# A change to a kernel

A Trainium2 kernel in raw Bass. Each change is traced through the code before it is run; then its result is given, and at the end why.

## The inputs

From the reference program:

~~~python
D_MODEL = 2048
BATCH = 1
SEQ = 256
DEPTH = 1
CHUNK = 64
Q_BLOCK = 128
ROPE_THETA = 10000.0
EPS = 1e-6
DA_HEADS = 8
DA_HEAD_DIM = 128
DA_V_DIM = 2 * DA_HEAD_DIM
DA_QK_WIDTH = DA_HEADS * 2 * DA_HEAD_DIM
DA_WIDTH = DA_HEADS * DA_V_DIM
RW_HEAD_DIM = 64
RW_HEADS = D_MODEL // RW_HEAD_DIM
RW_WIDTH = RW_HEADS * RW_HEAD_DIM
RW_DECAY_RANK = max(32, int(round(math.sqrt(D_MODEL) * 1.8 / 32)) * 32)
RW_AAA_RANK = max(32, int(round(math.sqrt(D_MODEL) * 1.8 / 32)) * 32)
RW_GATE_RANK = max(32, int(round(0.6 * D_MODEL ** 0.8 / 32)) * 32)
RW_GN_EPS = 1e-5 * RW_HEAD_DIM
RW_TOTAL = 3 * RW_WIDTH + RW_DECAY_RANK + RW_AAA_RANK + RW_GATE_RANK
D_FF = -(-8 * D_MODEL // (3 * 256)) * 256
OFF_DA_Q = 0
OFF_DA_K = OFF_DA_Q + DA_QK_WIDTH
OFF_DA_V = OFF_DA_K + DA_QK_WIDTH
OFF_RW = OFF_DA_V + DA_WIDTH
OFF_GATE = OFF_RW + RW_TOTAL
N_IN = OFF_GATE + 2 * D_MODEL
HEAD_DIM = 64
S5_CH = D_MODEL // 4
S5_GROUP = 16
S5_NG = S5_CH // S5_GROUP
S5_P = 64
NSA_KV = 4
def setup_inputs(seed=0):
    out = dict(first_inputs(seed))
    for name, value in second_inputs(seed + 1).items():
        if name != "x":
            out[name + "_2"] = value
    return out
def setup_inputs(seed=0):
    import zlib
    import numpy as np
    out = dict(_drawn_inputs(seed))
    spreads = {}
    factors = {'b_gate': 8.0,
     'rw_w_up': 4.356,
     'rw_k_k': 8.106,
     'rw_ln_b': 8.0,
     's5_lambda_re_2': 64.0,
     's5_lambda_im_2': 64.0,
     's5_log_dt_2': 64.0,
     's5_b_re_2': 64.0,
     's5_b_im_2': 64.0,
     's5_c_re_2': 64.0,
     's5_c_im_2': 64.0,
     's5_b_glu_2': 64.0,
     'nsa_cmp_pos_2': 35.389,
     'rel_bias_2': 6.234,
     'ffn_conv_b_2': 34.545,
     'ln_g_2': 8.275,
     'ln_b_2': 8.452}
    for name, (base, spread) in spreads.items():
        noise = np.random.default_rng([zlib.crc32(name.encode()), seed]).standard_normal(out[name].shape)
        drawn = base * np.exp(spread * noise) if base else spread * noise
        out[name] = __import__('jax').numpy.asarray(drawn.astype(out[name].dtype))
    for name, factor in factors.items():
        out[name] = (out[name] * factor).astype(out[name].dtype)
    return out
~~~

## The kernel

This version passes the check below. Parts that the changes do not touch are left out, as marked.

~~~python
import math
from contextlib import ExitStack
import numpy as np
import concourse.bass as bass
from concourse import mybir
F32 = mybir.dt.float32
ALU = mybir.AluOpType
ACT = mybir.ActivationFunctionType
AX = mybir.AxisListType
P = 128
D = 2048
T = 256
# ... lines 13 to 15 left out
DA_HEADS = 8
# ... lines 17 to 29 left out
NEG = -1e30
# ... lines 31 to 48 left out
        self.slot, self.bank, self.store = slot, bank, store
# ... lines 50 to 66 left out
    out, at, loads, ready, bank, store = {}, {}, [], [], 0, 0
# ... lines 68 to 83 left out
        at[name, u] = (here, bank, store)
# ... lines 85 to 89 left out
PLAN, UNIT_AT, LOADS, READY, N_SLOTS, N_STORED = plan()
# ... lines 91 to 114 left out
def constants():
# ... lines 116 to 136 left out
    s, t = (i % 64)[:, None], np.arange(64)[None, :]
    put("gram_mask", np.concatenate([s < t, s <= t], 1))
    q, k = i[:, None], i[None, :]
    diag = np.where(k // 64 <= q // 64, 0.0, NEG)
    put("chunk_mask", np.concatenate([np.zeros((P, P)), diag, diag], 1))
    put("later", i[:, None] > i[None, :])
    kk, qq = i[:, None], np.arange(T)[None, :]
    put("past_mask", np.concatenate([kk < qq, (kk < qq)[:, 0:P]], 1))
    return c
N_BUCKETS, MAX_DIST = 32, 1024
NSA_CONSTS = [("onehot_cmp", 8 * P), ("onehot_rows", T), ("cmp_add", 30), ("cmp_mul", 30),
              ("tab", 16), ("w2", 128), ("pos", 32), ("flip", P)]
NSA_AT, _at = {}, 0
for _n, _w in NSA_CONSTS:
    NSA_AT[_n] = (_at, _at + _w)
    _at += _w
NSA_CONST_W = _at
def bucket(dist):
    n = np.maximum(dist, 0)
    exact = N_BUCKETS // 2
    nf = np.maximum(n, 1).astype(np.float32)
    large = exact + (np.log(nf / np.float32(exact)) / np.float32(math.log(MAX_DIST / exact))
                     * np.float32(N_BUCKETS - exact)).astype(np.int32)
    return np.where(n < exact, n, np.minimum(large, N_BUCKETS - 1))
def nsa_constants(c):
    def put(name, value):
        a, b = NSA_AT[name]
        c[:value.shape[0], a:b] = value
    q = np.arange(T).reshape(2, 1, P)
    end = 16 * np.arange(15).reshape(1, 15, 1) + 31
    hot = (bucket(q - end)[None] == np.arange(N_BUCKETS)[:, None, None, None]).reshape(N_BUCKETS, 30, P)
    packed = np.zeros((4, N_BUCKETS, 8, P), np.float32)
    for u in range(30):
        packed[u % 4, :, u // 4, :] = hot[:, u, :]
    put("onehot_cmp", packed.reshape(P, 8 * P))
    put("onehot_rows", bucket(T - 1 - np.arange(T))[None, :] == np.arange(N_BUCKETS)[:, None])
    seen = (q >= end).transpose(2, 0, 1).reshape(P, 30)
    put("cmp_add", np.where(seen, 0.0, NEG))
    put("cmp_mul", seen)
    put("flip", 8.0 * np.eye(P)[::-1])
def build(nc, t_in, t_out):
    ctx = ExitStack()
    with ctx:
        def sb(name, shape):
            return ctx.enter_context(nc.sbuf_tensor(name, shape, F32))
        def scratch(name, shape):
            return nc.dram_tensor(name, shape, F32).ap()
        sems = {}
        def sem(name):
            if name not in sems:
                sems[name] = ctx.enter_context(nc.semaphore(name))
            return sems[name]
        ring = sb("weight_ring", [P, RING, SLOT])
        xT = sb("xT", [P, DB, T])
        hT = sb("hT", [P, DB, T])
        yT = sb("yT", [P, DB, T])
        ostage = sb("out_stage", [P, RING, 512])
        arena = sb("arena", [P, ARENA])
        consts = sb("consts", [P, CONST_W])
        params = sb("params", [P, 16 * len(NORMS) + MISC_W])
        small = sb("small", [P, 64])
        psg = [ctx.enter_context(nc.psum_tensor(f"product_bank{i}", [P, 512], F32)) for i in range(4)]
        pm = [ctx.enter_context(nc.psum_tensor(f"mixer_bank{i}", [P, 512], F32)) for i in range(4)]
        def const(name):
            a, b = CONST_AT[name]
            return consts[:, a:b]
        def norm_param(name):
            n = NORMS.index(name)
            return params[:, 16 * n:16 * n + 16]
        def misc(name):
            a, b = MISC_AT[name]
            return params[:, 16 * len(NORMS) + a:16 * len(NORMS) + b]
        def carve(*widths, at=0):
            out = []
            for w in widths:
                out.append(arena[:, at:at + w])
                at += w
            assert at <= ARENA, at
            return out
        units = scratch("units", [N_STORED, P, 512])
        keep = scratch("rwkv_keep", [RW_TILES, P, KEEP_W])
        l_units = scratch("l_units", [P, C * C])
        m_units = scratch("m_units", [P, C * C])
        bias_rows = scratch("bias_rows", [16, 384])
        kc_dram = scratch("kc_dram", [4, C, 16])
        weights = t_in["weights"]
        w_ready = [sem(f"weight_slot{s}_ready") for s in range(RING)]
        w_late = [sem(f"weight_slot{s}_second_half") for s in range(RING)]
        w_used = sem("weight_slots_used")
        bank_free = [sem(f"product_bank{s}_free") for s in range(4)]
        stored = [sem(f"out_stage{s}_stored") for s in range(RING)]
        def stream_weights(sp):
            for n, home in enumerate(LOADS):
                if n >= RING:
                    sp.wait_ge(w_used, n - RING + 1)
                if isinstance(home, int):
                    sp.dma_start(ring[:, n % RING, :], weights[home, :, :]).then_inc(w_ready[n % RING], 16)
                else:
                    for half in range(2):
                        q, (a, z) = (home[1] + half) // 3, PAIRS[(home[1] + half) % 3]
                        for row in range(2):
                            to = 2048 * half + 256 * (z - a) * row
                            sp.dma_start(ring[:, n % RING, to:to + 256 * (z - a)],
                                         weights[home[0] + 2 * q + row, :, 256 * a:256 * z])\
                                .then_inc((w_late if half else w_ready)[n % RING], 16)
                if n == UNIT_AT["mem_k", 1][0]:
                    nsa_loads(sp)
        def run(steps):
            for _ in steps:
                pass
        def beside(products_, mixer, every, lead=0):
            for _ in range(lead):
                next(products_, None)
            for n, _ in enumerate(mixer):
                for _ in range(every(n) if callable(every) else every):
                    next(products_, None)
        def weave(products_, mixer, every):
            beside(products_, mixer, every)
            run(products_)
        def chain(*parts):
            for part in parts:
                yield from part
        def groups(eng, st, peel=False):
            def over(body):
                for u in range(st.units):
                    body(0, u)
            return over
        def wait(eng, s, value):
            if not isinstance(value, int) or value > 0:
                eng.wait_ge(s, value)
        def products(pe, name, src, ready=None, count=1, chunks=1, after=None):
            st = PLAN[name]
            if ready and chunks == 1:
                pe.wait_ge(sem(ready), count)
            per_slot = max(1, int(1 / st.slots))
            slots = int(max(1, st.slots))
            def unit(i, j):
                b = (st.bank + j) % 4
                bank = psg[b]
                wait(pe, bank_free[b], i + (st.bank + j) // 4)
                after_sevens(pe, st.bank + j)
                for n in range(slots):
                    q = st.slot + (j // per_slot) * slots + n
                    s = q % RING
                    if j % per_slot == 0:
                        pe.wait_ge(w_ready[s], READY[q][0])
                    cols = 256 * per_slot
                    w = ring[:, s, 0:st.blocks * cols].rearrange("p (k n) -> p k n", n=cols)
                    w = w[:, :, (j % per_slot) * 256:(j % per_slot) * 256 + 256]
                    for half in range(2):
                        for k in range(st.blocks):
                            kk = n * st.blocks + k
                            if chunks > 1 and isinstance(i, int) and i == j == half == 0 and k % (DB // chunks) == 0:
                                pe.wait_ge(sem(ready), count - chunks + 1 + k // (DB // chunks))
                            if st.layout == "T":
                                lhs, rhs = w[:, k, half * P:half * P + P], src[:, kk, :]
                            else:
                                lhs, rhs = src[:, kk, half * P:half * P + P], w[:, k, :]
                            out = bank[:, half * T:half * T + T]
                            first = kk == 0 and (slots == 1 or half == 0)
                            mm = pe.matmul(out, lhs, rhs, start=first, stop=kk == slots * st.blocks - 1,
                                           skip_group_check=slots > 1)
                    if j % per_slot == per_slot - 1:
                        mm.then_inc(w_used, 1)
                if after:
                    after(j)
            groups(pe, st, peel=chunks > 1 or after is not None)(unit)
# ... lines 304 to 310 left out
        def sevens_before(name, count, like=lambda n: True):
# ... lines 312 to 366 left out
        def short_pe(pe, name, src, sums, combined, ready, count, after=None):
# ... lines 368 to 392 left out
        def unit_sevens(pe, name, u, blocks, sums, combined, ready=None, count=0):
            seq = UNIT_AT[name, u][1]
            X, Y = pair_of(name, u)
            if u < 2 and PLAN[name].bank not in SEVENS_END:
                for b in (psg.index(X), psg.index(Y)):
# ... lines 398 to 401 left out
            for g in range(n_groups):
# ... lines 403 to 409 left out
                for n, (bank, at, lhs, rhs) in enumerate([
                        (Y, 2, B11, A11), (Y, 0, s4, A22), (Y, 1, s1, S1),
                        (X, 0, B21, A12), (X, 3, B12, S3), (X, 1, s2, S2), (X, 2, B22, S4)]):
# ... lines 413 to 430 left out
        def recombine_dve(dve, name, u, first, u2, t_u3, left, right):
            pos, seq, _ = UNIT_AT[name, u]
            X, Y = pair_of(name, u)
            halves = lambda v: v.rearrange("p (h t) -> p h t", h=2)
            twice = lambda v: v.unsqueeze(1).to_broadcast([P, 2, P])
            dve.wait_ge(w_used, last_pos(name, u) + 1)
            dve.wait_ge(sem("sevens_first_copied"), sevens_unit(name, u))
            dve.tensor_tensor(u2, X[:, P:2 * P], first, ALU.add)
            dve.tensor_tensor(left[:, 0:P], X[:, 0:P], first, ALU.add)
            dve.drain()
            dve.tensor_tensor(halves(t_u3), halves(X[:, 2 * P:4 * P]), twice(u2), ALU.add)
# ... lines 442 to 445 left out
        def unit_quarters(pe, name, u, src, step=8):
# ... lines 447 to 472 left out
        def store_units(act, name):
            st = PLAN[name]
            def unit(i, j):
# ... lines 476 to 480 left out
                row = i * 4 + (st.store + j)
                act.dma_start(units[bass.ds(row, 1), :, :].rearrange("o p n -> p (o n)") if not isinstance(row, int)
                              else units[row, :, :], ostage[:, o, :]).then_inc(stored[o], 16)
            groups(act, st)(unit)
        def store_unit(act, name, u):
            pos, seq, row = UNIT_AT[name, u]
            b, o = seq % 4, row % RING
            act.wait_ge(w_used, pos + 1)
            wait(act, stored[o], 16 * (row // RING))
            act.activation(ostage[:, o, :], psg[b][:, :], ACT.Copy).then_inc(bank_free[b], 1)
            act.wait_ge(bank_free[b], seq // 4 + 1)
            act.dma_start(units[row, :, :], ostage[:, o, :]).then_inc(stored[o], 16)
# ... lines 493 to 512 left out
        def out_stage_idle(eng, name):
            for row in range(max(0, PLAN[name].store - RING), PLAN[name].store):
                eng.wait_ge(stored[row % RING], 16 * (row // RING + 1))
        def unit_stored(eng, name, u):
            row = UNIT_AT[name, u][2]
            eng.wait_ge(stored[row % RING], 16 * (row // RING + 1))
# ... lines 519 to 538 left out
        def bc_b(v, n=NB):
            return v.unsqueeze(1).to_broadcast([P, n, T])
# ... lines 541 to 547 left out
        def root_act(act, tag, bank, eps_col):
            sq, r = norm_space(tag)
            act.wait_ge(sem("norm_sum"), TURN[tag])
            act.activation(r, bank[:, 0:T], ACT.Sqrt, bias=small[:, eps_col:eps_col + 1]).then_inc(sem("norm_root"), 1)
# ... lines 552 to 582 left out
        def post_norm_act(act, name, gain, first, squares):
            for u in range(PLAN[name].units):
# ... lines 585 to 590 left out
                for n in (2 * u, 2 * u + 1):
                    act.activation(yT[:, n, :], yT[:, n, :], ACT.Identity, scale=norm_param(gain)[:, n:n + 1])
# ... lines 593 to 645 left out
        def ln_act(act, n):
            squares_act(act, f"ln{n}", yT, "ln_centred", NCK * n)
            root_act(act, f"ln{n}", pm[1], 3)
            for c, ck in enumerate(chunks_of):
                act.wait_ge(sem("ln_scaled"), NCK * (n - 1) + c + 1)
                for b in range(ck.start, ck.stop):
                    last = act.activation(xT[:, b, :], yT[:, b, :], ACT.Identity, bias=norm_param(f"ln_b{n - 1}")[:, b:b + 1],
                                          scale=norm_param(f"ln_g{n - 1}")[:, b:b + 1])
# ... lines 654 to 711 left out
        def rw1_dve(dve):
# ... lines 713 to 737 left out
            def tile(b, s):
# ... lines 739 to 782 left out
                m = const("gram_mask").unsqueeze(1).to_broadcast([P, 2, 128])
# ... lines 784 to 798 left out
        def rw1_act(act):
# ... lines 800 to 802 left out
            def keep_tile(i, s):
# ... lines 804 to 806 left out
                row = 2 * i + s
                stored_ = sem(f"rw1_keeps{s}")
                act.dma_start(keep[row, :, :], rw_keep[s]).then_inc(stored_, 16)
                lu = l_units.rearrange("(b u par) (s t) -> b par s u t", u=4, par=2, s=C)
                for par in range(2):
                    src = rw_L[s][64 * par:64 * par + 64, :].rearrange("p (u t) -> p u t", u=4)
                    act.dma_start(lu[row, par, :, :, :], src).then_inc(stored_, 16)
            def tile(i, s):
# ... lines 815 to 818 left out
                act.activation(rw["sg"], pm[3][:, 0:256], ACT.Sigmoid, bias=pcol(s, "w0"))
                act.activation(rw["a"], pm[3][:, 256:512], ACT.Sigmoid, bias=pcol(s, "a0"))
# ... lines 821 to 829 left out
                act.activation(rw["Pex"], rw["cumex"], ACT.Exp)
                act.activation(rw["Pin"], rw["cum"], ACT.Exp)
                act.activation(rw["Pinv"], rw["cum"], ACT.Exp, scale=-1.0).then_inc(sem("rw1_powers"), 1)
# ... lines 833 to 895 left out
        def inv_dve(dve):
            M = inv_M.rearrange("p (s t) -> p s t", s=C)
            dve.wait_ge(sem("inverse_moved"), 16)
            for s in range(1, C - 1):
                w = C - 1 - s
                tmp = inv_tmp[:, 0:s * w].rearrange("p (c t) -> p c t", c=s)
                dve.tensor_tensor(tmp, M[:, 0:s, s:s + 1].to_broadcast([P, s, w]),
                                  M[:, s:s + 1, s + 1:C].to_broadcast([P, s, w]), ALU.mult)
# ... lines 904 to 951 left out
        def rw2_pe(pe):
            def group(n):
                for c in range(NCH):
# ... lines 955 to 960 left out
                    row = lambda q, g, head: kept("rows", g, c, q * P + 64 * head, 64)[tb, :]
# ... lines 962 to 976 left out
                    for g, head in heads:
# ... lines 978 to 980 left out
                        terms.append((par, par, out, kept("GK", g, c, head * 128, 64)[tb, :], row(2, g, head)))
# ... lines 982 to 991 left out
                    for g, head in heads:
                        h, j = 2 * g + head, slice(64 * head, 64 * head + 64)
                        out = pm[3][j, g * 64:g * 64 + 64]
                        pe.matmul(out, row(0, g, head), r2_U[tb, h * 64:h * 64 + 64], start=True, stop=False)
                        mm = pe.matmul(out, row(1, g, head), row(2, g, head), start=False, stop=True)
# ... lines 997 to 1000 left out
                    for g, head in heads:
# ... lines 1002 to 1006 left out
                        terms.append((par, head, out, row(2, g, head), kept("GK", g, c, head * 128 + 64, 64)[tb, :]))
# ... lines 1008 to 1020 left out
        def rw2_act(act):
            def group(n):
# ... lines 1023 to 1038 left out
                for pair in range(GT // 2):
# ... lines 1040 to 1044 left out
                    act.activation(r2_sq, pm[1][:, :], ACT.Sqrt, bias=small[:, 2:3]).then_inc(sem("rw2_root"), 1)
# ... lines 1046 to 1048 left out
        def rw2_dve(dve):
            def group(n):
# ... lines 1051 to 1053 left out
                for c in range(NCH):
# ... lines 1055 to 1062 left out
                    dve.tensor_tensor(S3, S3, r2_PC[:, n % 2, :, c:c + 1].to_broadcast([P, GT, 64]), ALU.mult)\
# ... lines 1064 to 1094 left out
        SB_AT, NSA_AT_HEAD, XA_AT = DA_HEADS, DA_HEADS + 8, DA_HEADS + 8 + 16
# ... lines 1096 to 1112 left out
        def da_pe(pe):
# ... lines 1114 to 1118 left out
            def head(i, s):
# ... lines 1120 to 1130 left out
                mm.then_inc(sem("attn_scores"), 1)
# ... lines 1132 to 1135 left out
                pe.transpose(pm[2][:, 256:384], da_p[:, 128:256], const("identity")).then_inc(sem("attn_turned"), 1)
# ... lines 1137 to 1152 left out
        def da_dve(dve):
# ... lines 1154 to 1161 left out
            def head(i, s):
# ... lines 1163 to 1166 left out
                rep = lambda n: const(n).unsqueeze(1).to_broadcast([P, 2, T])
# ... lines 1168 to 1176 left out
                dve.wait_ge(sem("attn_scores"), h1)
# ... lines 1178 to 1181 left out
                dve.reduce_max(da_st[:, 0:2], S[:, :, 0:256], AX.X)
                dve.reduce_max(da_st[:, 2:4], S[:, :, 256:384], AX.X)
# ... lines 1184 to 1205 left out
                for e in range(2):
                    o = oaT[:, 2 * h + e, :] if isinstance(h, int) else \
                        arena[:, bass.ds(h * 512 + e * 256, 256)]
# ... lines 1209 to 1214 left out
        def da_act(act):
            act.wait_ge(sem("lam_steps"), 2)
            act.activation(da_st[:, 2:4], pm[0][:, 0:2], ACT.Exp).then_inc(sem("lam_steps"), 1)
            def head(i, s):
# ... lines 1219 to 1222 left out
                for qb, (a, z) in enumerate([(0, 256), (256, 384)]):
                    for m in range(2):
                        n = 2 * qb + m
                        act.activation(S[:, m, a:z], S[:, m, a:z], ACT.Exp, scale=float(P) ** -0.5,
                                       bias=da_st[:, 4 + n:5 + n], accum_out=da_st[:, 8 + n:9 + n])
# ... lines 1228 to 1236 left out
                act.activation(da_r, pm[2][:, 0:256], ACT.Sqrt, scale=1.0 / 256, bias=small[:, 1:2])\
# ... lines 1238 to 1311 left out
        def gates_act(act):
            def opened(u):
                for n in (2 * u, 2 * u + 1, 16 + 2 * u, 17 + 2 * u):
                    at = 16 * NORMS.index("b_gate_a") + n
                    last = act.activation(gates[:, n, :], gates[:, n, :], ACT.Sigmoid, bias=params[:, at:at + 1])
# ... lines 1317 to 1413 left out
        def s5_angles_act(act):
            act.wait_ge(sem("block1_done"), NCK)
            act.activation(q5("delta"), misc("log_dt"), ACT.Exp).then_inc(sem("s5_angle_steps"), 1)
            act.wait_ge(sem("s5_angle_steps"), 2)
            act.activation(q5("mag"), q5("a"), ACT.Exp)
            act.activation(q5("sin"), q5("r"), ACT.Sin)
            act.activation(q5("cos"), q5("rc"), ACT.Sin).then_inc(sem("s5_angle_steps"), 1)
        def s5_act(act):
# ... lines 1422 to 1428 left out
            for n in range(4):
                act.wait_ge(sem("s5_glu_sum"), n + 1)
                act.activation(s5yT[:, n, :], pm[n % 2][:, 0:T], ACT.Sigmoid, bias=misc("s5_b_glu")[:, n:n + 1])\
                    .then_inc(sem("s5_glu"), 1)
            yield
        def s5_dve(dve):
# ... lines 1435 to 1492 left out
            while m < T:
                br = Er[:, :, m - 1:m].to_broadcast([P, ST, m])
                bi = Ei[:, :, m - 1:m].to_broadcast([P, ST, m])
# ... lines 1496 to 1509 left out
            X = [s5_x[:, 256 * n:256 * n + 256] for n in range(8)]
            xr5, xi5, wr, wi, t1, t2, zr, zi = X
# ... lines 1512 to 1515 left out
            for i in range(ST):
# ... lines 1517 to 1535 left out
                mag = col("mag").to_broadcast([P, T])
# ... lines 1537 to 1612 left out
        HSCALE = 64.0 ** -0.5
# ... lines 1614 to 1619 left out
        def sb_pe(pe):
# ... lines 1621 to 1628 left out
            for h in range(SB_HEADS):
# ... lines 1630 to 1635 left out
                pe.matmul(pm[3][:, 256:384], k[:, P:T], q[:, P:T], start=True, stop=True).then_inc(sem("attn_scores"), 1)
# ... lines 1637 to 1648 left out
        def sb_act(act):
# ... lines 1650 to 1653 left out
            for h in range(SB_HEADS):
                if h:
                    output(h - 1)
                act.wait_ge(sem("attn_scores"), SB_AT + h + 1)
                act.activation(sb_e, pm[3][:, 0:384], ACT.Abs, scale=HSCALE)
                act.drain()
                act.activation(sb_e, sb_e, ACT.Exp, scale=-1.0)
                act.drain()
                act.activation(sb_e, sb_e, ACT.Ln, bias=1.0).then_inc(sem("sb_ln"), 1)
                yield
                yield
                yield
                yield
                act.wait_ge(sem("sb_expo"), h + 1)
                act.activation(sb_w, sb_z, ACT.Exp).then_inc(sem("sb_exp"), 1)
                yield
            output(SB_HEADS - 1)
            yield
        def sb_dve(dve):
            for h in range(SB_HEADS):
                yield
                dve.wait_ge(sem("sb_ln"), h + 1)
                dve.tensor_scalar(sb_z, pm[3][:, 0:384], HSCALE, 0.0, ALU.mult, ALU.max)
                dve.drain()
                dve.tensor_tensor(sb_e, sb_e, sb_z, ALU.add)
                dve.drain()
                dve.scalar_tensor_tensor(sb_l, sb_e, -1.0, const("past_mask"), ALU.mult, ALU.mult)
                dve.scalar_tensor_tensor(sb_z, pm[3][:, 0:384], HSCALE, sb_e, ALU.mult, ALU.subtract)
                dve.drain().then_inc(sem("sb_stay"), 1)
                yield
                yield
                dve.wait_ge(sem("sb_left"), h + 1)
                dve.tensor_tensor(sb_z, sb_z, pm[3][:, 0:384], ALU.add).then_inc(sem("sb_expo"), 1)
                yield
                dve.wait_ge(sem("sb_exp"), h + 1)
                dve.tensor_tensor(sb_w, sb_w, const("past_mask"), ALU.mult).then_inc(sem("attn_probs"), 1)
                yield
            yield
        NH, NG, NCMP = 16, 4, 15
        NSA_LOADED = (2048, 2048, 1024, 96, 768, 480, 4096, 2 * 1285)
        (n_q, n_kd, n_v, n_g, n_bias, n_BC, n_w, n_kcs) = carve(*NSA_LOADED)
        W1_AT = sum(NSA_LOADED[:6])
        at = sum(NSA_LOADED)
        n_oc = consts[:, CONST_AT["head_ones"][0]:CONST_AT["head_ones"][0] + NSA_CONST_W]
        assert CONST_AT["head_ones"][0] + NSA_CONST_W <= CONST_AT["later"][0]
        NSA_BUFS = (768, 768, 32, 256, 32)
        nsa_bufs = [carve(*NSA_BUFS, at=at + s * sum(NSA_BUFS)) for s in range(2)]
        n_rows = nsa_bufs[0][0]
        n_H, n_kc, n_vc, n_pos = carve(120, 64, 256, 2, at=at + 2 * sum(NSA_BUFS))
        n_w1 = n_w.rearrange("p (j m n) -> p j m n", j=2, m=16)
        nsa_banks = lambda h: pm[2 * (h % 2):2 * (h % 2) + 2]
        nqT = n_q.rearrange("p (b t) -> p b t", b=8)
        nkd = n_kd.rearrange("p (w g t) -> p w g t", w=2, g=NG)
        nv = n_v.rearrange("p (w h e) -> p w h e", w=2, h=2)
        nkcs = n_kcs.rearrange("p (j g t) -> p j g t", j=2, g=NG + 1)
        nbias = n_bias.rearrange("p (s n) -> p s n", s=2)
        nBC = n_BC.rearrange("p (q h n) -> p q h n", q=2, h=NH)
        ng = n_g.rearrange("p (q h) -> p q h", q=2)
        def nc_(name):
            a, b = NSA_AT[name]
            return n_oc[:, a:b]
        def nsa_loads(sp):
            stage_stored(sp, "nk")
            sp.wait_ge(sem("s5_done"), 1)
            load = lambda d, s, name="nsa_in": sp.dma_start(d, s).then_inc(sem(name), 16)
            load(n_w1, t_in["cmp_w1"], "nsa_compress_in")
            for j in range(2):
                u = row_of("nkc", j)
                for par in range(2):
                    src = u[64 * par:64 * par + 64, :].rearrange("p (g t) -> p g t", g=2)
                    load(nkcs[0:64, j, par:NG:2, 0:256], src, "nsa_compress_in")
                    load(nkcs[64:128, j, par:NG:2, 0:255], src[:, :, 1:256], "nsa_compress_in")
            for j in range(2):
                u = row_of("nk", j)
                for par in range(2):
                    src = u[64 * par:64 * par + 64, :].rearrange("p (g t) -> p g t", g=2)
                    for base in (0, 64):
                        load(nkd[base:base + 64, j, par:NG:2, :], src)
            for n in range(4):
                load(n_q[:, 512 * n:512 * n + 512], row_of("nq", n))
            stage_stored(sp, "ng")
            load(ng, row_of("ng", 0).rearrange("p (q n) -> p q n", q=2)[:, :, 0:48])
            for j in range(2):
                unit_stored(sp, "nv", j)
                load(n_v[:, 512 * j:512 * j + 512], row_of("nv", j), "nsa_values_in")
        def nsa_pool(pool):
            pool.wait_ge(sem("bias_rows_ready"), 1)
            pool.dma_start(bias_rows, n_rows[0:16, 0:384]).then_inc(sem("bias_rows_stored"), 16)
            pool.wait_ge(sem("bias_rows_stored"), 16)
            for h in range(NH):
                if h == 2:
# ... lines 1745 to 1754 stand in the diff
        N_LOADS, N_COMPRESS = 16 * (4 + 8 + 1), 16 * (1 + 8)
        def nsa_pe(pe):
            pe.wait_ge(sem("consts_loaded"), ALL_CONSTS)
            pe.wait_ge(sem("attn_head_done"), SB_AT + SB_HEADS)
            tab = nc_("tab")[0:32, :]
            pe.matmul(pm[0][0:16, 0:256], tab, nc_("onehot_rows")[0:32, :], start=True, stop=True)
            oc = nc_("onehot_cmp")
            for rows in range(4):
                if rows:
                    pe.drain()
                for u in range(rows, 2 * NCMP, 4):
                    r = slice(32 * rows, 32 * rows + 32)
                    mm = pe.matmul(pm[1][:, u * 16:u * 16 + 16], oc[r, u // 4 * P:u // 4 * P + P], nc_("tab")[r, :],
                                   start=True, stop=True)
            mm.then_inc(sem("compress_steps"), 1)
            run(unit_quarters(pe, "ng", 0, xT))
            pe.wait_ge(sem("nsa_compress_in"), N_COMPRESS)
            pe.wait_ge(sem("nsa_pos"), 1)
            for j in range(2):
                for m in range(16):
                    rhs = nkcs[:, j, :, 2 * m:2 * m + 16 * (NCMP - 1) + 1:16]
                    mm = pe.matmul(pm[3][:, 80 * j:80 * j + 75], n_w1[:, j, m, :], rhs, start=m == 0, stop=m == 15)
            mm.then_inc(sem("compress_steps"), 1)
            run(unit_quarters(pe, "nv", 0, xT))
            pe.wait_ge(sem("compress_steps"), 3)
            w2k, w2v = nc_("w2")[:, 0:64], nc_("w2")[:, 64:128]
            for half in range(2):
                pe.matmul(pm[2][64 * half:64 * half + 64, 0:60], w2k, n_H[:, 0:60], start=True, stop=True)
            for g in range(NG):
                mm = pe.matmul(pm[3][0:NCMP, 64 * g:64 * g + 64], n_H[:, 60 + 15 * g:75 + 15 * g], w2v, start=True, stop=True)
            mm.then_inc(sem("compress_steps"), 1)
            run(unit_quarters(pe, "nv", 1, xT))
            pe.wait_ge(sem("compress_steps"), 5)
            pe.wait_ge(sem("nsa_in"), N_LOADS)
            pe.wait_ge(sem("bias_rows_ready"), 1)
            memory = chain(*(unit_quarters(pe, name, u, yT, step=4) for name, u in LATE[3:]))
            def scores(h):
                r, b, g = slice(64 * (h % 2), 64 * (h % 2) + 64), h // 2, h // 4
                bank = nsa_banks(h)
# ... lines 1794 to 1805 stand in the diff
                mm.then_inc(sem("attn_scores"), 1)
            def turn(h):
                n_s, n_pt, n_cs, n_ct, n_st = nsa_bufs[h % 2]
                bank = nsa_banks(h)
                pe.wait_ge(sem("attn_probs"), NSA_AT_HEAD + h + 1)
                for w in range(2):
                    p = n_s[:, 384 * w:384 * w + 384]
                    pe.transpose(bank[w][:, 0:128], p[:, 256:384], const("identity"))
                    pe.transpose(bank[w][:, 128:256], p[:, 0:128], const("identity"))
                    pe.transpose(bank[w][:, 256:384], p[:, 128:256], const("identity"))
                for qb in range(2):
                    mm = pe.transpose(bank[qb][0:NCMP, 384:512], n_cs[:, 16 * qb:16 * qb + 15], const("identity"))
                mm.then_inc(sem("attn_turned"), 1)
            def output(h):
                n_s, n_pt, n_cs, n_ct, n_st = nsa_bufs[h % 2]
                r, g = slice(64 * (h % 2), 64 * (h % 2) + 64), h // 4
                pe.wait_ge(sem("attn_pt"), NSA_SOFT_AT + h + 1)
                if h == 0:
                    pe.wait_ge(sem("nsa_values_in"), 32)
                out = nsa_banks(h)[0][r, 0:256]
                pe.matmul(out, n_vc[0:NCMP, 64 * g:64 * g + 64], n_ct[0:NCMP, :], start=True, stop=False)
                for w in range(2):
                    v = nv[:, w, :, 64 * g:64 * g + 64]
                    pt = n_pt[:, 384 * w:384 * w + 384]
                    pe.matmul(out, v[:, 0, :], pt[:, 0:256], start=False, stop=False)
                    mm = pe.matmul(out[:, P:256], v[:, 1, :], pt[:, 256:384], start=False, stop=w == 1)
                mm.then_inc(sem("attn_out"), 1)
            scores(0)
            for h in range(NH):
                if h + 1 < NH:
                    scores(h + 1)
                turn(h)
                if h == 0:
                    pe.wait_ge(sem("mem_loaded"), 32)
                next(memory, None)
                output(h)
                if h % 2 == 0:
                    next(memory, None)
            run(memory)
            pe.wait_ge(sem("attn_head_done"), NSA_AT_HEAD + NH)
        def nsa_act(act):
            store_unit(act, "ng", 0)
            act.wait_ge(sem("compress_steps"), 2)
            act.activation(n_pos, pm[3][:, 60:141:80], ACT.Copy)
            act.drain()
            for j in range(2):
                act.activation(n_H[:, 60 * j:60 * j + 60], pm[3][:, 80 * j:80 * j + 60], ACT.Gelu_apprx_tanh,
                               bias=n_pos[:, j:j + 1])
            act.drain().then_inc(sem("compress_steps"), 1)
            store_unit(act, "nv", 0)
            act.wait_ge(sem("compress_steps"), 4)
            act.activation(n_kc[:, 0:60], pm[2][:, 0:60], ACT.Copy)
            act.activation(n_vc[0:NCMP, :], pm[3][0:NCMP, 0:256], ACT.Copy)
            act.drain().then_inc(sem("compress_steps"), 1)
            store_unit(act, "nv", 1)
            act.wait_ge(sem("nsa_in"), N_LOADS)
            act.activation(ng, ng, ACT.Sigmoid).then_inc(sem("nsa_gates"), 1)
            def exponentials(h):
                n_s, n_pt, n_cs, n_ct, n_st = nsa_bufs[h % 2]
                act.wait_ge(sem("attn_max"), NSA_SOFT_AT + h + 1)
                for w in range(2):
# ... lines 1867 to 1873 stand in the diff
                    act.activation(s, s, ACT.Exp, bias=n_st[:, 12 + qb:13 + qb])
                act.drain().then_inc(sem("attn_exp"), 1)
            exponentials(0)
            for h in range(NH):
                n_s, n_pt, n_cs, n_ct, n_st = nsa_bufs[h % 2]
                bank = nsa_banks(h)
                r, b = slice(64 * (h % 2), 64 * (h % 2) + 64), h // 2
                act.wait_ge(sem("attn_turned"), NSA_SOFT_AT + h + 1)
                for w in range(2):
                    act.activation(n_pt[:, 384 * w:384 * w + 384], bank[w][:, 0:384], ACT.Copy)
                for qb in range(2):
                    act.activation(n_ct[0:NCMP, qb * P:qb * P + P], bank[qb][0:NCMP, 384:512], ACT.Copy)
                act.drain().then_inc(sem("attn_pt"), 1)
                if h + 1 < NH:
                    exponentials(h + 1)
                act.wait_ge(sem("attn_out"), NSA_AT_HEAD + h + 1)
                act.activation(hT[r, 8 + b, :], bank[0][r, 0:256], ACT.Copy).then_inc(sem("attn_head_done"), 1)
                if h in (5, 11):
                    store_unit(act, *LATE[3 + h // 6])
            store_unit(act, *LATE[5])
        def nsa_dve(dve):
            dve.wait_ge(sem("consts_loaded"), ALL_CONSTS)
            dve.memset(nkcs[:, :, NG, :], 0.0)
            dve.drain()
            dve.tensor_copy(nkcs[:, :, NG, 0:32:2], nc_("pos").rearrange("p (j m) -> p j m", j=2))\
                .then_inc(sem("nsa_pos"), 1)
# ... lines 1900 to 1906 stand in the diff
            dve.wait_ge(sem("nsa_gates"), 1)
            cadd = nc_("cmp_add").rearrange("p (q n) -> p q n", q=2)
            cmul = nc_("cmp_mul").rearrange("p (q n) -> p q n", q=2)
            for h in range(NH):
                n_s, n_pt, n_cs, n_ct, n_st = nsa_bufs[h % 2]
                bank = nsa_banks(h)
                cs = n_cs.rearrange("p (q n) -> p q n", q=2)[:, :, 0:15]
                dve.wait_ge(sem("attn_scores"), NSA_AT_HEAD + h + 1)
                dve.scalar_tensor_tensor(cs, bank[0][:, 384:416].rearrange("p (q n) -> p q n", q=2)[:, :, 0:15], HSCALE,
# ... lines 1916 to 1924 stand in the diff
                dve.tensor_scalar(n_st[:, 8:12], n_st[:, 0:4], -HSCALE, None, ALU.mult)
                dve.tensor_scalar(n_st[:, 12:14], n_st[:, 4:6], -1.0, None, ALU.mult).then_inc(sem("attn_max"), 1)
                dve.wait_ge(sem("attn_exp"), NSA_SOFT_AT + h + 1)
                dve.tensor_tensor(cs, cs, cmul, ALU.mult)
                dve.drain()
                dve.reduce_sum(n_st[:, 20:22], cs, AX.X)
                dve.drain()
                dve.tensor_scalar(n_st[:, 16:22], n_st[:, 16:22], 1e-30, None, ALU.max)
                dve.drain()
                dve.reciprocal(n_st[:, 16:22], n_st[:, 16:22])
                dve.drain()
                f = n_st[:, 24:30].rearrange("p (w q) -> p q w", w=3)
                s = n_st[:, 16:22].rearrange("p (w q) -> p q w", w=3)
                dve.tensor_tensor(f[:, :, 0:2], s[:, :, 0:2], ng[:, :, 3 * h + 1:3 * h + 3], ALU.mult)
                dve.tensor_tensor(f[:, :, 2:3], s[:, :, 2:3], ng[:, :, 3 * h:3 * h + 1], ALU.mult)
                dve.drain()
                for w in range(2):
                    for qb, (a, z) in enumerate([(256, 384), (0, 256)]):
                        v = n_s[:, 384 * w + a:384 * w + z]
                        dve.tensor_scalar(v, v, n_st[:, 24 + 2 * w + qb:25 + 2 * w + qb], None, ALU.mult)
                for qb in range(2):
                    v = n_cs[:, 16 * qb:16 * qb + 15]
                    last = dve.tensor_scalar(v, v, n_st[:, 28 + qb:29 + qb], None, ALU.mult)
                last.then_inc(sem("attn_probs"), 1)
        o2_sums = [arena[:, W1_AT + 3072 * n:W1_AT + 3072 * n + 3072] for n in range(2)]
        o2_combined = combined_in_place(hT, *carve(1024, 1024, 1024, at=3072))
        o2_temps = carve(P, T, at=18432)
        o2_first = carve(P, P, at=18432 + P + T)
        def o2_sums_of(u):
            return o2_sums[u % 2]
        def out2_pool(pool):
            pool.wait_ge(sem("compress_steps"), 2)
            for u in range(8):
                if u >= 2:
                    group_used(pool, "out2", u - 2, 0)
                sum_weights(pool, "out2", u, 0, o2_sums_of(u))
                if u == 2:
                    xa_pool(pool)
        def out2_pe(pe):
            short_pe(pe, "out2", hT, o2_sums_of, o2_combined, "attn_head_done", NSA_AT_HEAD + NH,
                     unit_sums(pe, "out2", yT, "ln_mean"))
            squares_pe(pe, "ln1", pm[1])
        def out2_act(act):
            for u in range(8):
                long_first_act(act, "out2", u, o2_first)
        def out2_dve(dve):
            dve.wait_ge(sem("attn_head_done"), NSA_AT_HEAD + NH)
            combine_source_dve(dve, "out2", source_blocks(hT), o2_combined)
            for u in range(8):
                two = slice(2 * u, 2 * u + 2)
                recombine_dve(dve, "out2", u, o2_first[u % 2], *o2_temps, yT[:, 2 * u, :], yT[:, 2 * u + 1, :])
                dve.drain()
                dve.scalar_tensor_tensor(yT[:, two, :], xT[:, two, :], ALPHA, yT[:, two, :], ALU.mult, ALU.add)\
                    .then_inc(sem("ln_units"), 1)
            ln_rest_dve(dve, 1)
        XH = 4
        (x_q, x_k, x_v) = carve(1024, 1024, 1024)
        x_bufs = [carve(512, 512, 8, at=6144 + 1032 * h) for h in range(XH)]
        xoT = arena[:, 5120:5120 + 1024].rearrange("p (b t) -> p b t", b=XH)
        def xa_pool(pool):
            stage_stored(pool, "mem_k")
            stage_stored(pool, "mem_v")
            for n in range(2):
                for dst, name in ((x_k, "mem_k"), (x_v, "mem_v")):
                    pool.dma_start(dst[:, 512 * n:512 * n + 512], row_of(name, n)).then_inc(sem("xa_in"), 16)
        def xa_pe(pe):
            pe.wait_ge(sem("xa_in"), 64)
            kept_units(pe, "xq")
            for h in range(XH):
                q, k = x_q[:, h * T:h * T + T], x_k[:, h * T:h * T + T]
                for qb in range(2):
                    mm = pe.matmul(pm[h][:, qb * T:qb * T + T], q[:, qb * P:qb * P + P], k, start=True, stop=True)
                mm.then_inc(sem("attn_scores"), 1)
            def turn(h):
                x_s, x_pt, x_st = x_bufs[h]
                pe.wait_ge(sem("attn_probs"), XA_AT + h + 1)
                for kb in range(2):
                    for qb in range(2):
                        mm = pe.transpose(psg[h][:, kb * T + qb * P:kb * T + qb * P + P],
                                          x_s[:, qb * T + kb * P:qb * T + kb * P + P], const("identity"))
# ... lines 2005 to 2018 left out
        def xa_act(act):
            sc = float(P) ** -0.5
            def exponentials(h):
                x_s, x_pt, x_st = x_bufs[h]
                act.wait_ge(sem("attn_max"), XA_SOFT_AT + h + 1)
                for qb in range(2):
                    act.activation(x_s[:, qb * T:qb * T + T], pm[h][:, qb * T:qb * T + T], ACT.Exp, scale=sc,
                                   bias=x_st[:, 2 + qb:3 + qb], accum_out=x_st[:, 4 + qb:5 + qb])
# ... lines 2027 to 2041 left out
        def xa_dve(dve):
            def maxima(h):
                x_s, x_pt, x_st = x_bufs[h]
                dve.wait_ge(sem("attn_scores"), XA_AT + h + 1)
                dve.reduce_max(x_st[:, 0:2], pm[h][:, :].rearrange("p (q k) -> p q k", q=2), AX.X)
# ... lines 2047 to 2100 left out
        def conv_act(act):
            act.wait_ge(sem("conv_zero"), 1)
            act.wait_ge(sem("conv_in"), 16)
            for u in range(PLAN["up2"].units):
# ... lines 2105 to 2113 left out
                for h in range(2):
                    last = act.activation(V[:, h, :], U[:, h, 2:258], ACT.Identity, scale=col(h, 2), bias=col(h, 3))
# ... lines 2116 to 2413 left out
~~~

## The check

Each version is built for the chip and then run in the instruction-level simulator with its race detector on. The run must end, and the outputs must be finite and agree with the reference within bounds. A version can fail by a data race, a semaphore race, a deadlock, NaN or inf, wrong values, a read of memory that it has not written, or a refusal by the build. The simulator fills memory that was never written with NaN and refuses most reads of bytes that still belong to an earlier tile. The race detector takes semaphore waits and drains, with what follows from them, as order. Queue order serves between TensorE's matmuls and transposes, except in the row-tile case below; on another engine it does not order a compute instruction's write after an earlier compute instruction's read, whatever the distance. It also counts as data races, when nothing orders them, two engines on one PSUM bank and 32-partition quadrant, reads included; two matmuls from different row tiles of one tiling mode into one bank and quadrant; and two Pool instructions in which different Q7 cores both read or both write the same 16 partitions, the cores being counted from each operand's start partition. A wait on an engine's compute instruction covers its earlier compute instructions. Most reads of SBUF or PSUM bytes last written under another tensor's name are refused, padding included.

## Change 1, to the kernel above

~~~diff
--- before.py
+++ after.py
@@ -1745,10 +1745,10 @@
                     pool.wait_ge(sem("s5_done"), 1)
                     pool.dma_start(yT[:, :, :], t_in["memT"]).then_inc(sem("mem_loaded"), 16)
                 if h >= 2:
-                    pool.wait_ge(sem("attn_scores"), NSA_AT_HEAD + h - 1)
+                    pool.wait_ge(sem("nsa_biased"), 2 * (h - 1))
                 row = bias_rows[h, :]
-                tile_ = bass.AP(row.tensor, row.offset, [[1, P], [1, 256]])
-                diag = bass.AP(row.tensor, row.offset + 128, [[1, P], [1, 128]])
+                tile_ = bass.AP(row.tensor, row.offset + P - 1, [[-1, P], [1, 256]])
+                diag = bass.AP(row.tensor, row.offset + 128 + P - 1, [[-1, P], [1, 128]])
                 pool.dma_start(nbias[:, h % 2, 0:256], tile_).then_inc(sem(f"nsa_bias{h % 2}"), 16)
                 pool.dma_start(nbias[:, h % 2, 256:384], diag).then_inc(sem(f"nsa_bias{h % 2}"), 16)
         ALL_CONSTS = 16 * (1 + 2 + P // N_BUCKETS)
@@ -1794,12 +1794,10 @@
                 q = nqT[r, b, :]
                 if h >= 2:
                     pe.wait_ge(sem("attn_head_done"), NSA_AT_HEAD + h - 1)
-                pe.wait_ge(sem(f"nsa_bias{h % 2}"), 32 * (h // 2 + 1))
                 for w in range(2):
                     k = nkd[r, w, g, :]
-                    pe.matmul(bank[w][:, 0:384], nc_("flip"), nbias[:, h % 2, :], start=True, stop=False)
-                    pe.matmul(bank[w][:, 0:256], q[:, P:T], k, start=False, stop=False)
-                    pe.matmul(bank[w][:, 256:384], q[:, 0:P], k[:, 0:P], start=False, stop=True)
+                    pe.matmul(bank[w][:, 0:256], q[:, P:T], k, start=True, stop=True)
+                    pe.matmul(bank[w][:, 256:384], q[:, 0:P], k[:, 0:P], start=True, stop=True)
                 for qb in range(2):
                     mm = pe.matmul(bank[0][:, 384 + 16 * qb:384 + 16 * qb + 15], q[:, qb * P:qb * P + P],
                                    n_kc[r, 15 * g:15 * g + 15], start=True, stop=True)
@@ -1867,7 +1865,7 @@
                     for qb, (a, z) in enumerate([(256, 384), (0, 256)]):
                         n = 2 * w + qb
                         s = n_s[:, 384 * w + a:384 * w + z]
-                        act.activation(s, nsa_banks(h)[w][:, a:z], ACT.Exp, scale=HSCALE, bias=n_st[:, 8 + n:9 + n],
+                        act.activation(s, s, ACT.Exp, scale=HSCALE, bias=n_st[:, 8 + n:9 + n],
                                        accum_out=n_st[:, 16 + n:17 + n])
                 for qb in range(2):
                     s = n_cs[:, 16 * qb:16 * qb + 15]
@@ -1900,7 +1898,7 @@
             dve.wait_ge(sem("compress_steps"), 1)
             dve.wait_ge(sem("attn_head_done"), SB_AT + SB_HEADS)
             dve.memset(n_rows[0:16, 256:384], NEG)
-            dve.tensor_copy(n_rows[0:16, 0:256], pm[0][0:16, 0:256])
+            dve.tensor_scalar(n_rows[0:16, 0:256], pm[0][0:16, 0:256], 1 / HSCALE, None, ALU.mult)
             dve.tensor_copy(nBC, pm[1][:, 0:480].rearrange("p (q n h) -> p q h n", q=2, h=NH))
             dve.drain().then_inc(sem("bias_rows_ready"), 1)
             dve.wait_ge(sem("bias_rows_stored"), 16)
@@ -1916,9 +1914,14 @@
                                          nBC[:, :, h, :], ALU.mult, ALU.add)
                 dve.drain()
                 dve.tensor_tensor(cs, cs, cadd, ALU.add)
+                dve.wait_ge(sem(f"nsa_bias{h % 2}"), 32 * (h // 2 + 1))
                 for w in range(2):
-                    dve.reduce_max(n_st[:, 2 * w:2 * w + 1], bank[w][:, 256:384], AX.X)
-                    dve.reduce_max(n_st[:, 2 * w + 1:2 * w + 2], bank[w][:, 0:256], AX.X)
+                    dve.tensor_tensor(n_s[:, 384 * w:384 * w + 384], bank[w][:, 0:384], nbias[:, h % 2, :], ALU.add)\
+                        .then_inc(sem("nsa_biased"), 1)
+                dve.drain()
+                for w in range(2):
+                    dve.reduce_max(n_st[:, 2 * w:2 * w + 1], n_s[:, 384 * w + 256:384 * w + 384], AX.X)
+                    dve.reduce_max(n_st[:, 2 * w + 1:2 * w + 2], n_s[:, 384 * w:384 * w + 256], AX.X)
                 dve.drain()
                 dve.reduce_max(n_st[:, 4:6], cs, AX.X)
                 dve.drain()
~~~

### Trace

1. The hunks in order.
 - Pool: for h >= 2 the wait becomes `nsa_biased >= 2*(h-1)`. The two DRAM source patterns over `bias_rows[h]` get partition step -1 and start 127 elements later.
 - PE `scores`: the `nsa_bias` wait and the `flip` matmul go. Both score matmuls become `start=True, stop=True`.
 - ACT `exponentials`: the input changes from the PSUM bank to `s`, a slice of `n_s`, in place.
 - DVE setup: `n_rows[0:16, 0:256]` is scaled by 1/HSCALE from `pm[0]`.
 - DVE head loop: a wait on `nsa_bias{h%2}`, two adds of bank and `nbias` into `n_s` with `nsa_biased` increments, a drain, and maxima taken from `n_s`.

2. Values of the bias. Before, `nbias[p, n] = row[p + n]`, and `flip` (8 on the anti-diagonal) gave out[q, n] = 8·row[127-q+n]. Now `nbias[p, n] = row[127-p+n]`. HSCALE = 64^-0.5 = 0.125, so 1/HSCALE = 8 and the row already carries the factor. For the diagonal tile both forms give 8·row[255-q+n] on the unmasked part. `onehot_rows` puts distance 255-m at index m, so the diagonal tile has distance q-n, and n > q lands on index 256 or more, the masked part. Column order matches: nbias 0:256 goes with bank 0:256 (`q[:, P:T]`), and 256:384 with `q[:, 0:P]`.

3. Is the mask still strong enough? `n_rows[0:16, 256:384]` holds -1e30, no longer multiplied by 8. After the exponent's scale it is -1.25e29, so exp gives 0. Each diagonal row keeps at least n = q, so its maximum is finite. The compressed path's `nBC` comes from `pm[1]`, is not scaled, and is still added to HSCALE·score. Values agree.

4. Bounds of the source patterns. Tile: start 127. Partition 0 covers 127..382, and partition 127 covers 0..255. Diagonal: start 255. Partition 0 covers 255..382, and partition 127 covers 128..255. All lie within 0..383 of the row, for h = 0 and for h = 15. All 16×384 elements were written by the DMA awaited with `pool.wait_ge(sem("bias_rows_stored"), 16)`. The last dimension stays contiguous. The negative step is on the DRAM side, so the SBUF partition rule is not involved. The Trainium skill does not say whether a DMA source may step backwards; it names only backward steps for VectorE. This remains a residual risk of a refusal, with no line showing one.

5. Legality on DVE. `tensor_tensor(n_s, bank[w][:, 0:384], nbias[:, h % 2, :], ALU.add)` has one PSUM and one SBUF input. The PSUM page of the Trainium skill allows at most one tensor input from PSUM. Shapes are [128, 384] each, fp32, starting at partition 0. The setup `tensor_scalar` reads PSUM partitions 0:16 and writes SBUF, with an immediate. Both are acceptable.

6. Can `nbias` be overwritten too early? Each head increments `nsa_biased` by 2. At h = 2 Pool waits for 2, which are head 0's two adds. At h = 7 it waits for 12 (heads 0..5), so head 5's slot 1 has been read. At h = 15 it waits for 28 (heads 0..13), and head 13 used slot 1. All increments are on DVE adds in order, and each fires on completion. The read finishes before the rewrite.

7. Can the `nsa_bias` counts mix? DVE waits 32 at h = 0 and 1, 64 at h = 2 and 3, and 256 at h = 14 and 15. Each head adds 2×16. Head h+2's DMAs on the same semaphore are issued only after `nsa_biased` reaches 2(h+1), from adds standing behind DVE's wait for head h. So the count cannot exceed 32·(h//2+1) before that wait passes, and reaching it needs both DMAs. No semaphore race.

8. Cycle? DVE head h needs Pool's DMAs for h and PE's scores. Pool's DMAs for h need DVE head h-2. PE scores(h) need `attn_head_done` of head h-2. DVE's edges stay in the same head, and the other two go to an earlier head. Head 0: `bias_rows_ready` comes before `bias_rows_stored`, then the DMAs, and DVE's earlier wait on `bias_rows_stored` is met by Pool without DVE's loop. The `s5_done` wait at h == 2 depends on the preceding stage. No cycle.

9. Who else used `n_s` before DVE's new write? For h = 0 it is also `n_rows`, read by Pool's DMA; DVE passes `dve.wait_ge(sem("bias_rows_stored"), 16)` first. For h >= 2 the last readers are PE's `turn(h-2)` transposes. They precede `attn_out` of h-2, on which ACT's `attn_head_done` waits; PE waits for that before scores(h), and DVE waits for `attn_scores` of h. Example h = 2: `pe.wait_ge(..., NSA_AT_HEAD + 1)` orders it. For h = 1 the region's first write moves from ACT to DVE. DVE has waited on `nsa_gates`, which covers ACT's earlier work, and on `attn_scores`, which follows PE's wait for the previous attention stage. Earlier owners' left-out lines are not visible, but both waits span them.

10. DVE and ACT on `n_s`. The adds are followed by `dve.drain()`, so the maxima read finished data. ACT waits for `attn_max`, placed on a DVE instruction after the adds and maxima; this covers both the read-after-write and the maxima reads before ACT overwrites in place. Each ACT slice is disjoint: 256:384 and 0:256 for each w. DVE returns after `attn_exp`, which sits on ACT's drain. The cs add before the new block is still drained before `reduce_max(n_st[:, 4:6], cs)`.

11. PE without its bias wait. For h = 0, banks `pm[0]` and `pm[1]` were last read by DVE's setup copies; PE keeps `wait_ge(sem("bias_rows_ready"), 1)`. For h = 1, `pm[2]` and `pm[3]` were read by ACT before `compress_steps` 5, which PE waits for. For h >= 2 the `attn_head_done` wait remains; DVE's bank reads lie before `attn_max`, so before `attn_probs`, `turn` and `output`. No read of `nbias` by PE remains.

12. Accumulation bits and row tiles. The second `start=True` clears the bits of columns 0:256, but not data, and nothing accumulates on those columns afterwards; a later output starts again with `start=True`. Could the missing full-array matmul expose two row tiles in one bank? Bank parity equals head parity, so all score matmuls of a bank use the same rows 0:64 or 64:128. The previous writers of other shapes are separated by the waits of step 11.

13. Bank collisions: DVE on head h+1 reads the other pair of banks from those ACT copies for head h. ACT's exponent no longer reads PSUM, so there is one sharer fewer. For the same head, ACT's bank copies follow `attn_turned`, after DVE's reads.

14. Later Pool work: `out2_pool` begins after the loop. Its earlier knowledge of `attn_scores` is kept, since `nsa_biased` 28 follows the scores of head 13. Its writes at `W1_AT` are guarded by `compress_steps`. The one new semaphore name is small against the 256 on the core, of which some are reserved; the total in use is in left-out lines.

15. Weighing. Values, counts and both buffer reuses close. The riskiest new access is DVE's write of `n_s`, closed by the `attn_head_done` wait ahead of `scores(h)` and, for head 0, by the `bias_rows_stored` wait. The backward DMA source step is the only point without a supporting rule. The forecast is a pass.

Verdict before the run: it passes the check (chance of passing: 85 in 100).

### Result

The version was refused by the build.

~~~text
ValueError: I-1590: neuron-cc cannot compile the DMA traced at kernel.py:1752. Its source access pattern on bias_rows is [[-1, 128], [1, 256]] ([step, count] in elements, after Bass reshaped it to match the other side), starting at element 127. Dim 0 has a step of -1, and only a later dim may step backwards through DRAM. Issue one DMA for each step of dim 0, or copy in forward order and reorder afterwards (a matmul with a flipped identity reverses the partitions of finite values).
  line 2414, in kernel: r = run_bass_kernel_spmd(nc, [arrays], core_ids=[0])
~~~

## Trying a fix

Step 4 raised this risk: the refused [[-1, 128], [1, 256]] from element 127 is `tile_` with P = 128, and `diag` carries the same leading -1. Storing 128 copies of each row lets a positive step of 383 reach element 127-p+n in copy p, keeping the `flip` matmul gone.

~~~diff
--- before.py
+++ after.py
@@ -218,5 +218,5 @@
         l_units = scratch("l_units", [P, C * C])
         m_units = scratch("m_units", [P, C * C])
-        bias_rows = scratch("bias_rows", [16, 384])
+        bias_rows = scratch("bias_rows", [16, P, 384])
         kc_dram = scratch("kc_dram", [4, C, 16])
         weights = t_in["weights"]
@@ -1739,5 +1739,6 @@
         def nsa_pool(pool):
             pool.wait_ge(sem("bias_rows_ready"), 1)
-            pool.dma_start(bias_rows, n_rows[0:16, 0:384]).then_inc(sem("bias_rows_stored"), 16)
+            pool.dma_start(bias_rows, n_rows[0:16, 0:384].unsqueeze(1).to_broadcast([16, P, 384]))\
+                .then_inc(sem("bias_rows_stored"), 16)
             pool.wait_ge(sem("bias_rows_stored"), 16)
             for h in range(NH):
@@ -1747,7 +1748,7 @@
                 if h >= 2:
                     pool.wait_ge(sem("nsa_biased"), 2 * (h - 1))
-                row = bias_rows[h, :]
-                tile_ = bass.AP(row.tensor, row.offset + P - 1, [[-1, P], [1, 256]])
-                diag = bass.AP(row.tensor, row.offset + 128 + P - 1, [[-1, P], [1, 128]])
+                row = bias_rows[h, :, :]
+                tile_ = bass.AP(row.tensor, row.offset + P - 1, [[383, P], [1, 256]])
+                diag = bass.AP(row.tensor, row.offset + 128 + P - 1, [[383, P], [1, 128]])
                 pool.dma_start(nbias[:, h % 2, 0:256], tile_).then_inc(sem(f"nsa_bias{h % 2}"), 16)
                 pool.dma_start(nbias[:, h % 2, 256:384], diag).then_inc(sem(f"nsa_bias{h % 2}"), 16)
~~~

Both sources now step forward, and copy p at 384·p plus 127-p+n is 127 + 383·p + n, the bias wanted. The highest element is 49023 of 49152, inside one head's copies. The wait on `bias_rows_stored` still covers the whole store. The new risks are the zero-step SBUF source of that store and its 2048 runs of 1536 bytes on the Pool queue. A broadcast source is legal, so a pass is likely. Chance of passing: 82 in 100.

The patched version passed the check.

The run confirms the patch for the check; the patched version was not run on a chip. It cures the fault: both sources step 383 forward, and partition p reads index 127-p+n of copy p for the tile and 255-p+n for the diagonal. Apart from these two patterns the change is kept whole. The price is space: `bias_rows` grows from 16 × 384 to 16 × 128 × 384 elements. `tile_` and `diag` were mended together, so no run tested either alone.

## Why change 1 failed

The rule is the build's own: in a DMA's DRAM source only a later dim may step backwards, so dim 0, which feeds the partitions here, may not. Before the change both sources stepped 1 in dim 0, and the matmul with `flip` reversed the partitions on TensorE, where no DMA pattern was involved. The change moved that reversal into dim 0.

On a chip. The build refuses this version, so no program exists and nothing reaches a chip.

The trace in hindsight. Step 4 reached the exact place and let it through. It checked the bounds of `[[-1, P], [1, 256]]` correctly, then left the backward step as a residual risk of a refusal. Step 15 again called it the only point without a supporting rule, ranked DVE's write of `n_s` as the riskiest new access, and turned the open point into a pass. The printed code gave a hint: the passing kernel read forward with `[[1, P], [1, 256]]` and left the reversal of the partitions to a matmul with `nc_("flip")`, which also scaled the bias by 8 and put it into the bank. That does not state the rule, but it made the new leading -1 the most doubtful operand of the diff.

Step 4 also says that backward steps are named only for VectorE. The TensorE page of the Trainium skill gives a column step range of -1,023 to 1,024 for the fast weight load as well; neither concerns a DMA. The values, the semaphore counts and the buffer reuse in steps 2, 6, 7 and 9 stand on recount. The patched version keeps the semaphore and buffer lines of the change, and its new patterns deliver the same values.

To carry over. When a change makes a DMA read DRAM backwards, check the sign of the step in dim 0 of the DRAM source as well as its bounds. The build message here refuses a backward leading step, while a forward step of row length minus one over repeated rows reads the same values.
